# A change to a kernel

A Trainium2 kernel in Tile for eight cores. Each change is traced through the code before it is run; then its result is given, and at the end why.

## The inputs

From the reference program:

~~~python
D_MODEL = 1024
BATCH = 1
SEQ = 2048
DEPTH = 1
N_MEM = 256
GRID_W = 64
HEAD_DIM = 128
D_MIX = 2 * D_MODEL
A_WIDTH = D_MIX // 2
A_HEADS = A_WIDTH // HEAD_DIM
A_KV_HEADS = A_HEADS // 4
A_GROUP = A_HEADS // A_KV_HEADS
A_KV_WIDTH = A_KV_HEADS * HEAD_DIM
Q_BLOCK = 128
ROPE_AXIS_DIM = HEAD_DIM // 2
ROPE_THETA = 10000.0
B_WIDTH = D_MIX // 4
B_HEADS = B_WIDTH // HEAD_DIM
B_QKV_WIDTH = 3 * B_WIDTH
N_DIR = 2
CONV_K = 5
CHUNK = 64
M_WIDTH = D_MIX // 4
M_HEADS = M_WIDTH // HEAD_DIM
IN_WIDTHS = (A_WIDTH, A_KV_WIDTH, A_KV_WIDTH, B_QKV_WIDTH, N_DIR * B_HEADS, N_DIR * B_HEADS, M_WIDTH, D_MIX)
IN_WIDTH = A_WIDTH + 2 * A_KV_WIDTH + B_QKV_WIDTH + 2 * N_DIR * B_HEADS + M_WIDTH + D_MIX
EPS = 1e-6
kernel_name = "hybrid_parallel_axialgqa_gdeltanet_memxattn"
_drawn_inputs = setup_float32
def setup_float32(seed: int = 0) -> dict:
    key = jax.random.key(0)
    ks = jax.random.split(key, 16)
    f32 = jnp.float32
    nrm = lambda k, shp: jax.random.normal(k, shp, f32)
    dt = jnp.exp(jax.random.uniform(ks[8], (DEPTH, N_DIR, B_HEADS), f32, np.log(1e-3), np.log(1e-1)))
    return {
        "x": nrm(ks[0], (BATCH, SEQ, D_MODEL)),
        "mem": nrm(ks[1], (BATCH, N_MEM, D_MODEL)),
        "norm_pre_w": 1.0 + 0.02 * nrm(ks[2], (DEPTH, D_MODEL)),
        "w_in": nrm(ks[3], (DEPTH, D_MODEL, IN_WIDTH)) * D_MODEL ** -0.5,
        "q_norm_w": 1.0 + 0.02 * nrm(ks[4], (DEPTH, HEAD_DIM)),
        "k_norm_w": 1.0 + 0.02 * nrm(ks[5], (DEPTH, HEAD_DIM)),
        "conv_w": nrm(ks[6], (DEPTH, CONV_K, B_QKV_WIDTH)) * CONV_K ** -0.5,
        "a_log": jnp.log(jax.random.uniform(ks[7], (DEPTH, N_DIR, B_HEADS), f32, 1.0, 16.0)),
        "dt_bias": dt + jnp.log(-jnp.expm1(-dt)),
        "delta_norm_w": 1.0 + 0.02 * nrm(ks[9], (DEPTH, HEAD_DIM)),
        "mem_norm_w": 1.0 + 0.02 * nrm(ks[10], (DEPTH, D_MODEL)),
        "w_mem_kv": nrm(ks[11], (DEPTH, D_MODEL, 2 * M_WIDTH)) * D_MODEL ** -0.5,
        "w_out": nrm(ks[12], (DEPTH, D_MIX, D_MODEL)) * D_MIX ** -0.5,
        "norm_post_w": 1.0 + 0.02 * nrm(ks[13], (DEPTH, D_MODEL)),
    }
def setup_float32(seed=0):
    import zlib
    import numpy as np
    out = dict(_drawn_inputs(seed))
    spreads = {}
    factors = {'q_norm_w': 8.0,
     'k_norm_w': 8.0,
     'delta_norm_w': 3.708,
     'mem_norm_w': 8.0,
     'norm_post_w': 3.878}
    for name, (base, spread) in spreads.items():
        noise = np.random.default_rng([zlib.crc32(name.encode()), seed]).standard_normal(out[name].shape)
        drawn = base * np.exp(spread * noise) if base else spread * noise
        out[name] = __import__('jax').numpy.asarray(drawn.astype(out[name].dtype))
    for name, factor in factors.items():
        out[name] = (out[name] * factor).astype(out[name].dtype)
    return out
def setup_inputs():
    return {k: jnp.asarray(v).astype(jnp.bfloat16) for k, v in setup_float32(0).items()}
~~~

## The kernel

This version passes the check below. Parts that the changes do not touch are left out, as marked.

~~~python
import math
import ml_dtypes
import numpy as np
import concourse.bass as bass
from concourse import mybir
BF = mybir.dt.bfloat16
F32 = mybir.dt.float32
U16 = mybir.dt.uint16
ACT = mybir.ActivationFunctionType
ALU = mybir.AluOpType
AX = mybir.AxisListType
PSUM = bass.MemoryType.PSUM
GROUP = [list(range(8))]
S = 2048
D = 1024
TOK = 256
NT = 16
EPS = 1e-6
ALL = ("core_a", "core_b", "hbm")
C_MNEG, C_ID, C_BD, C_M5, C_M5T, C_M6T, C_INC = (128 * i for i in range(7))
C_IST = 896
C_MST = 928
C_ROT = 1088
C_SEL = 1216
C_D = 1232
C_W = 1234
def input_shard_spec():
    return {
        "x": (None, ALL, None),
        "w_mem_kv": (None, None, ALL),
        "a_log": (None, "hbm", ("core_a", "core_b")),
        "dt_bias": (None, "hbm", ("core_a", "core_b")),
    }
def _dir_table():
    tab = np.zeros((2, 128, C_W), np.float32)
    r = np.arange(128)
    for d in range(2):
        t = tab[d]
        row, col = r[:, None], r[None, :]
        before = (row < col) if d == 0 else (row > col)
        upto = before | (row == col)
        t[:, C_MNEG : C_MNEG + 128] = np.where(upto, 0.0, -30000.0)
        t[:, C_ID : C_ID + 128] = np.eye(128)
        t[:, C_BD : C_BD + 128] = (row // 32) == (col // 32)
        after = (row > col) if d == 0 else (row < col)
        def lev(l):
            return after & ((row >> l) != (col >> l)) & ((row >> (l + 1)) == (col >> (l + 1)))
        t[:, C_M5 : C_M5 + 128] = lev(5)
        t[:, C_M5T : C_M5T + 128] = lev(5).T
        t[:, C_M6T : C_M6T + 128] = lev(6).T
        t[:, C_INC : C_INC + 128] = upto
        for p in range(128):
            t[p, C_IST + p % 32] = 1.0
        for l in range(5):
            m = lev(l)[:32, :32]
            t[:, C_MST + 32 * l : C_MST + 32 * (l + 1)] = np.tile(m, (4, 1))
        for i in range(128):
            q = (i % 64) // 32
            if q == 0:
                t[i + 32, C_ROT + i] = -1.0
            else:
                t[i - 32, C_ROT + i] = 1.0
        for p in range(64):
            t[p, C_SEL + p // 4] = 1.0
        t[:, C_D] = d
        t[:, C_D + 1] = 1 - d
    return tab.reshape(256, C_W).astype(ml_dtypes.bfloat16)
def _rope_table():
    inv = 10000.0 ** (-np.arange(0, 64, 2, dtype=np.float64) / 64)
    tok = np.arange(S)
    ang = np.zeros((128, S))
    for d in range(128):
        pos = tok // 64 if d < 64 else tok % 64
        ang[d] = pos * inv[d % 32]
    out = np.zeros((8, 128, 2, TOK), np.float32)
    for c in range(8):
        a = ang[:, c * TOK : (c + 1) * TOK]
        out[c, :, 0] = np.cos(a)
        out[c, :, 1] = np.sin(a)
    return out.reshape(1024, 2 * TOK)
def kernel(tc, ins, outs):
    nc = tc.nc
    out = outs[0]
    pe, ve, sc, gp, sy = nc.tensor, nc.vector, nc.scalar, nc.gpsimd, nc.sync
    lowp = nc.allow_low_precision(reason="bf16 operands, fp32 accumulation")
    lowp.__enter__()
    x, mem, w_in = ins["x"], ins["mem"], ins["w_in"]
    dirt = nc.inline_tensor(_dir_table(), name="dirtab")
    ropet = nc.inline_tensor(_rope_table(), name="ropetab")
    pid_s = sy.partition_id()
    dir_a = sc.partition_id() % 2
    dir_p = pe.partition_id() % 2
    import contextlib
    es = contextlib.ExitStack()
    P = es.enter_context(tc.tile_pool(name="main", bufs=1))
    W = es.enter_context(tc.tile_pool(name="wts", bufs=5))
    T2 = es.enter_context(tc.tile_pool(name="tmp2", bufs=2))
    T1 = es.enter_context(tc.tile_pool(name="tmp1", bufs=1))
    T3 = es.enter_context(tc.tile_pool(name="tmp3", bufs=3))
    PS = es.enter_context(tc.tile_pool(name="ps", bufs=2, space=PSUM))
    pa_open = tc.tile_pool(name="pa", bufs=4, space=PSUM)
    PD = pa_open.__enter__()
    def behind(inst, others):
        for o in others:
            tc.add_manual_dep(
                inst.ins, o.ins.name, mybir.DependencyInfo(mybir.DependencyClass.NoSync, mybir.DependencyReason.DATA), reason="activation table order"
            )
        return inst
    early_ln, silus, late_ln, sends, mids, soft = [], [], [], [], [], []
    def acc(name="s"):
        return PS.tile([128, 1024], F32, name=name, tag="s")
    def after(inst, other):
        tc.add_manual_dep(inst.ins, other.ins.name, mybir.DependencyInfo(mybir.DependencyClass.Sync, mybir.DependencyReason.DATA), reason="load behind exchange")
    def wload(col, tick=None):
        t = W.tile([128, 8, 512], BF, name="w", tag="w")
        ld = sy.dma_start(out=t[:], in_=w_in[0].rearrange("(k p) c -> p k c", p=128)[:, :, col : col + 512])
        if tick is not None:
            after(ld, tick)
        return t
    sc.preload_act_table_set("natural_log_exp_and_others")
    xt = P.tile([128, 2, D], BF, name="xt", tag="xt4")
    for t in range(2):
        sy.dma_start(out=xt[:, t, :], in_=x[0, t * 128 : (t + 1) * 128, :])
    cb = P.tile([128, C_W], BF, name="cb")
    sy.dma_start(out=cb[:], in_=dirt[bass.ds((pid_s % 2) * 128, 128), :])
    vec = P.tile([128, 64], BF, name="vec")
    V_PRE, V_MEM, V_Q, V_K, V_DN, V_AL, V_DT, V_CW = 0, 8, 16, 17, 18, 19, 20, 24
    sc.dma_start(out=vec[:, V_PRE : V_PRE + 8], in_=ins["norm_pre_w"][0].rearrange("(k p) -> p k", p=128))
    wab = P.tile([128, 8, 16], BF, name="wab")
    sc.dma_start(out=wab[:], in_=w_in[0].rearrange("(k p) c -> p k c", p=128)[:, :, 3072:3088])
    wq_b = wload(1536)
    sy.dma_start(out=vec[:, V_MEM : V_MEM + 8], in_=ins["mem_norm_w"][0].rearrange("(k p) -> p k", p=128))
    for nm, c in (("q_norm_w", V_Q), ("k_norm_w", V_K), ("delta_norm_w", V_DN)):
        sy.dma_start(out=vec[:, c : c + 1], in_=ins[nm][0].rearrange("(p o) -> p o", o=1))
    sy.dma_start(out=vec[:, V_AL : V_AL + 1], in_=ins["a_log"][0].to_broadcast([128, 1]))
    sy.dma_start(out=vec[:, V_DT : V_DT + 1], in_=ins["dt_bias"][0].to_broadcast([128, 1]))
    wk_b = wload(2048)
    wv_b = wload(2560)
    cwv = ins["conv_w"][0].rearrange("t (s c) -> s c t", s=3)
    for s in range(3):
        sy.dma_start(
            out=vec[:, V_CW + 5 * s : V_CW + 5 * (s + 1)],
            in_=cwv[s, bass.ds((pid_s // 2) * 128, 128), :],
        )
    w_kv = wload(1024)
    w_z = []
    vf = P.tile([128, 64], F32, name="vf")
    ident = cb[:, C_ID : C_ID + 128]
    ones_bf = P.tile([128, 128], BF, name="ones_bf")
    ve.memset(ones_bf[:], 1.0)
    ones_f = P.tile([128, 128], F32, name="ones_f")
    gp.memset(ones_f[:], 1.0)
    dflag = P.tile([128, 2], F32, name="dflag")
    incf = P.tile([128, 128], F32, name="incf")
    epst = P.tile([128, 1], F32, name="epst")
    gp.memset(epst[:], EPS)
    mhalf = P.tile([128, 1], F32, name="mhalf")
    gp.memset(mhalf[:], -0.5)
    qkvp = P.tile([128, 3, S + 4], BF, name="qkvp", tag="q12")
    ve.memset(qkvp[:, :, 0:2], 0.0)
    ve.memset(qkvp[:, :, S + 2 : S + 4], 0.0)
    with tc.manual_schedule(engines={mybir.EngineType.PE}):
        warm = P.tile([128, 512], BF, name="warm", tag="h4")
        gp.memset(warm[:], 0.0)
        pwarm = acc("pwarm")
        for i in range(14):
            pe.matmul(pwarm[:, 0:512], lhsT=warm[:, 0:128], rhs=warm[:], start=True, stop=True)
        def norm_transpose(src, vcol, name, pool, tag):
            junk = T1.tile([128, D], BF, name="junk", tag="junk")
            ss = P.tile([128, 2], F32, name=name + "ss")
            for t in range(2):
                behind(sc.activation(junk[:], src[:, t, :], ACT.Square, accum_out=ss[:, t : t + 1]), mids[:1])
            rs = P.tile([128, 2], F32, name=name + "rs")
            gp.tensor_scalar(out=rs[:], in0=ss[:], scalar1=1.0 / D, scalar2=EPS, op0=ALU.mult, op1=ALU.add)
            gp.tensor_tensor(out=rs[:], in0=rs[:], in1=mhalf[:].to_broadcast([128, 2]), op=ALU.pow)
            xs = P.tile([128, 2, D], BF, name=name + "xs", tag="xs4")
            for t in range(2):
                ve.tensor_scalar(out=xs[:, t, :], in0=src[:, t, :], scalar1=rs[:, t : t + 1], scalar2=None, op0=ALU.mult)
            ht = P.tile([128, 8, TOK], BF, name=name + "ht", tag="h4" if name == "x" else "mh4")
            for b in range(2):
                tr = pool.tile([128, 4, TOK], BF, name="trx", tag=tag)
                for j in range(4):
                    for t in range(2):
                        k = b * 4 + j
                        pe.transpose(tr[:, j, t * 128 : (t + 1) * 128], xs[:, t, k * 128 : (k + 1) * 128], ident)
                for j in range(4):
                    k = b * 4 + j
                    if b == 0:
                        ve.tensor_scalar(out=ht[:, k, :], in0=tr[:, j, :], scalar1=vf[:, vcol + k : vcol + k + 1], scalar2=None, op0=ALU.mult)
                    else:
                        sc.activation(ht[:, k, :], tr[:, j, :], ACT.Copy, scale=vf[:, vcol + k : vcol + k + 1])
            return ht
        ve.tensor_copy(out=vf[:, 0:8], in_=vec[:, 0:8])
        hT = norm_transpose(xt, V_PRE, "x", PD, "d")
        def proj_T(ps, w, wc, start_col):
            for k in range(8):
                mm = pe.matmul(ps[:, start_col : start_col + TOK], lhsT=w[:, k, wc : wc + 128], rhs=hT[:, k, :], start=(k == 0), stop=(k == 7))
            return mm
        send1 = P.tile([128, 8, 768], BF, name="send1", tag="s12")
        sendab = P.tile([128, 8, 4], F32, name="sendab")
        pab = PD.tile([128, 32], F32, name="pab", tag="d")
        for t in range(2):
            for k in range(8):
                pe.matmul(pab[:, t * 16 : t * 16 + 16], lhsT=hT[:, k, t * 128 : (t + 1) * 128], rhs=wab[:, k, :], start=(k == 0), stop=(k == 7))
        for t in range(2):
            for ab in range(2):
# ... lines 207 to 210 left out
        abr = P.tile([128, 8, 4], F32, name="abr")
        with tc.collective(replica_groups=GROUP, shared_outs=[abr[:]], sems=1) as cc:
            (rsem,) = cc.sems
            i1 = cc.remote_dma_broadcast_einops(abr[:], sendab[:], remote_sem=rsem, rearrange="R p S f -> S p R f")
            cc.wait_inc(rsem, i1, acquire=[abr[:]])
        def exchange(a, b, stream):
            with tc.collective(replica_groups=GROUP, shared_outs=[qkvp[:, a:b]], sems=1, stream=stream) as cc:
                (rsem,) = cc.sems
                i2 = cc.remote_dma_broadcast_einops(
                    qkvp[:, a:b, 2 : S + 2],
                    send1[:, :, a * TOK : b * TOK].rearrange("p S (s f) -> p S s f", s=b - a),
                    remote_sem=rsem,
                    rearrange="R p S s f -> S p s (R f)",
                )
                cc.wait_inc(rsem, i2, acquire=[qkvp[:, a:b]])
        for s, wt in enumerate((wq_b, wk_b, wv_b)):
            if s == 2:
# ... lines 228 to 231 left out
            for hp in range(2):
                dst = send1[:, hp * 4 : hp * 4 + 4, s * TOK : (s + 1) * TOK].rearrange("p (h d) f -> p h d f", d=2)
                src = ps[:, hp * 512 : hp * 512 + 512].rearrange("p (h f) -> p h f", h=2).unsqueeze(2).to_broadcast([128, 2, 2, TOK])
                if hp == 0:
                    sc.copy(dst, src)
                else:
                    sends.append(ve.tensor_copy(out=dst, in_=src))
        behind(ve.tensor_copy(out=vf[:, 8:21], in_=vec[:, 8:21]), sends[:2])
# ... lines 240 to 243 left out
        memt = P.tile([128, 2, D], BF, name="memt", tag="m4")
        after(sy.dma_start(out=memt[:], in_=mem[0].rearrange("(t p) d -> p t d", p=128)), sends[2])
        wm = P.tile([128, 8, 128], BF, name="wm")
        after(sy.dma_start(out=wm[:], in_=ins["w_mem_kv"][0].rearrange("(k p) c -> p k c", p=128)), sends[2])
        rope = P.tile([128, 2, TOK], F32, name="rope", tag="r2")
        after(sy.dma_start(out=rope[:], in_=ropet[bass.ds(pid_s * 128, 128), :].rearrange("p (a b) -> p a b", a=2)), sends[2])
        def rope_consts(vcol, scale, name):
            wv = vf[:, vcol : vcol + 1]
            cs = P.tile([128, TOK], BF, name=name + "c")
            ve.tensor_scalar(out=cs[:], in0=rope[:, 0, :], scalar1=wv, scalar2=scale, op0=ALU.mult, op1=ALU.mult)
            rt = P.tile([128, 128], BF, name=name + "r")
            ve.tensor_scalar(out=rt[:], in0=cb[:, C_ROT : C_ROT + 128], scalar1=wv, scalar2=None, op0=ALU.mult)
            sn = P.tile([128, TOK], BF, name=name + "s")
            ve.tensor_scalar(out=sn[:], in0=rope[:, 1, :], scalar1=scale, scalar2=None, op0=ALU.mult)
            return cs, sn, rt
        rk_c = rope_consts(V_K, 1.0, "rk")
        rq_c = rope_consts(V_Q, 128.0**-0.5, "rq")
        def rope_raw(ps):
            raw = T2.tile([128, 512], BF, name="raw", tag="raw")
            ve.tensor_copy(out=raw[:], in_=ps)
            sq = T2.tile([128, 512], BF, name="sq", tag="sq")
            sc.activation(sq[:], ps, ACT.Square)
            return raw, sq
        def rope_norm(ps, prt, pss, consts, dst, en, early=None):
            cs, sn, rt = consts
            raw, sq = early or rope_raw(ps)
            pe.matmul(prt, lhsT=rt[:], rhs=raw[:], start=True, stop=True)
            pe.matmul(pss, lhsT=ones_bf[:], rhs=sq[:], start=True, stop=True)
            rb = T2.tile([128, 512], F32, name="rsb", tag="rsb")
            if en is ve:
                ve.tensor_scalar(out=rb[:], in0=pss, scalar1=1.0 / 128, scalar2=EPS, op0=ALU.mult, op1=ALU.add)
                ex = None
            else:
                behind(sc.activation(rb[:], pss, ACT.Ln, scale=1.0 / 128, bias=epst[:]), late_ln)
                ex = sc.activation(rb[:], rb[:], ACT.Exp, scale=-0.5)
            t1 = T2.tile([128, 512], F32, name="rt1", tag="rt1")
            v = lambda a: a.rearrange("p (h f) -> p h f", h=2)
            gp.tensor_tensor(out=v(t1[:]), in0=v(raw[:]), in1=cs[:].unsqueeze(1).to_broadcast([128, 2, TOK]), op=ALU.mult)
            t2 = T1.tile([128, 512], F32, name="rt2", tag="junk")
            ve.tensor_tensor(out=v(t2[:]), in0=v(prt), in1=sn[:].unsqueeze(1).to_broadcast([128, 2, TOK]), op=ALU.mult)
            gp.tensor_tensor(out=t1[:], in0=t1[:], in1=t2[:], op=ALU.add)
            if en is ve:
                return t1, rb
            en.tensor_tensor(out=dst, in0=t1[:], in1=rb[:], op=ALU.mult)
            return ex
        send2 = T2.tile([128, 1032], BF, name="send2", tag="pp")
        gp.memset(send2[:, 512:1032], 1.0)
# ... lines 291 to 298 left out
        def keys():
            return rope_norm(pk[:, 0:512], pk[:, 512:1024], pv[:, 512:1024], rk_c, send2[:, 0:512], ve)
        sendm = P.tile([128, 2, 130], BF, name="sendm")
        gp.memset(sendm[:], 1.0)
        abf = abr[:].rearrange("p r (t a) -> p a (r t)", a=2)
        abo = P.tile([128, 2, 16], F32, name="abo")
        abt = P.tile([128, 2, 16], F32, name="abt")
# ... lines 306 to 310 left out
        spx = P.tile([128, 2, 16], F32, name="spx")
        ve.tensor_scalar(out=spx[:, 0, :], in0=abo[:, 0, :], scalar1=vf[:, V_DT : V_DT + 1], scalar2=None, op0=ALU.add)
        ve.tensor_scalar(out=spx[:, 1, :], in0=abo[:, 1, :], scalar1=-1.0, scalar2=None, op0=ALU.mult)
        spa = P.tile([128, 2, 16], F32, name="spa")
# ... lines 315 to 318 left out
        eal = P.tile([128, 1], F32, name="eal")
        early_ln.append(sc.activation(eal[:], vf[:, V_AL : V_AL + 1], ACT.Exp))
        gt = P.tile([128, 16], F32, name="gt")
        ve.tensor_scalar(out=gt[:], in0=spa[:, 0, :], scalar1=eal[:], scalar2=-1.0, op0=ALU.mult, op1=ALU.mult)
        pg = PD.tile([128, 32], F32, name="pg", tag="d")
        pe.matmul(pg[:, 0:16], lhsT=incf[:], rhs=gt[:], start=True, stop=True)
        pe.matmul(pg[:, 16:32], lhsT=ones_f[:], rhs=gt[:], start=True, stop=True)
        gc = P.tile([128, 32], F32, name="gc")
        ve.tensor_copy(out=gc[:], in_=pg[:])
        dg = P.tile([128, 15, 128], BF, name="dg", tag="d4")
# ... lines 329 to 335 left out
        qs = P.tile([128, 3, S], BF, name="qs", tag="s12")
        slot_off = [(dir_a * (15 - 2 * t) + t) * 128 for t in range(NT)]
        def bank(i):
            return PD.tile([128, 2, 2, 128], F32, name="pc", tag="d")
# ... lines 340 to 350 left out
        sqd = P.tile([128, 2, S], BF, name="sqd", tag="e8")
        qk_silus = list(silus)
        qk_silus.append(behind(sc.activation(sqd[:, 1], qs[:, 1], ACT.Square), silus))
        cv = P.tile([128, 1024], F32, name="cv", tag="ge8")
        for a in range(5):
            src = qkvp[:, 2, a : a + 1024]
            wa = vf[:, V_CW + 10 + a : V_CW + 11 + a]
            if a == 0:
                behind(sc.activation(cv[:], src, ACT.Copy, scale=wa), qk_silus[:4])
            else:
                ve.scalar_tensor_tensor(out=cv[:], in0=src, scalar=wa, in1=cv[:], op0=ALU.mult, op1=ALU.add)
        for b in range(2):
# ... lines 363 to 374 left out
        for i in range(4):
            t = W.tile([128, 4, D], BF, name="w", tag="w")
            sy.dma_start(out=t[:], in_=ins["w_out"][0, i * 512 : (i + 1) * 512, :].rearrange("(k p) c -> p k c", p=128))
            w_o.append(t)
        npw = P.tile([128, D], BF, name="npw")
        sy.dma_start(out=npw[:], in_=ins["norm_post_w"][0:1, :].to_broadcast([128, D]))
        pqs = [acc("pq0")]
        for j in range(4):
# ... lines 383 to 388 left out
    kv = P.tile([128, 8, 1032], BF, name="kv")
    with tc.collective(replica_groups=GROUP, shared_outs=[kv[:]], sems=1, stream=1) as cc:
        (rsem,) = cc.sems
        i1 = cc.remote_dma_broadcast_einops(kv[:], send2[:], remote_sem=rsem, repeat="R p f -> S p R f")
        cc.wait_inc(rsem, i1, acquire=[kv[:]])
    pss = PD.tile([128, 32], F32, name="pss2", tag="d")
    ve.tensor_tensor(out=sqd[:, 0], in0=qs[:, 0], in1=qs[:, 0], op=ALU.mult)
# ... lines 396 to 399 left out
    lnr = P.tile([128, 32], F32, name="lnr")
# ... lines 401 to 403 left out
    crr = P.tile([128, 3, 16], F32, name="crr")
# ... lines 405 to 408 left out
    scl = P.tile([128, 5, 16], F32, name="scl")
# ... lines 410 to 413 left out
    sce = P.tile([128, 5, 16], F32, name="sce")
    mids.append(sc.activation(sce[:], scl[:], ACT.Exp))
    kt_s, r2_s, kb_s, dc_s, bv_s = (sce[:, i, :] for i in range(5))
    r2b = P.tile([128, 16], BF, name="r2b")
    ve.tensor_copy(out=r2b[:], in_=r2_s)
    rows = P.tile([128, 3, 16, 4], BF, name="rows")
# ... lines 420 to 423 left out
    prw = PD.tile([64, 3, 128], BF, name="prw", tag="d")
    for i in range(3):
        pe.transpose(prw[:, i, :], rows[:, i].rearrange("p t f -> p (t f)"), ident)
    r12 = P.tile([128, 256], BF, name="r12")
    gp.memset(r12[:], 0.0)
    ve.tensor_copy(out=r12[0:64, :], in_=prw[:, 1:3, :].rearrange("p a b -> p (a b)"))
    ltx = P.tile([128, 16, 128], BF, name="ltx", tag="d4")
    lt0 = P.tile([128, 128], BF, name="lt0")
# ... lines 432 to 442 left out
    E = P.tile([128, 16, 2, 128], BF, name="E", tag="e8")
    GE = P.tile([128, 16, 2, 128], BF, name="GE", tag="ge8")
    for tp in range(8):
        pe_t = PD.tile([128, 2, 2, 128], F32, name="pet", tag="d")
        for j in range(2):
            t = tp * 2 + j
            dst = pe_t[:, j].rearrange("p a b -> p (a b)")
            pe.matmul(dst, lhsT=ltx[:, t, :], rhs=r12[:], start=True, stop=False)
            pe.matmul(pe_t[:, j], lhsT=ident, rhs=mneg2.unsqueeze(1).to_broadcast([128, 2, 128]), start=False, stop=True)
        mids.append(sc.activation(E[:, tp * 2 : tp * 2 + 2], pe_t[:], ACT.Exp))
        pg_t = PD.tile([128, 2, 2, 128], F32, name="pgt", tag="d")
        for j in range(2):
            t = tp * 2 + j
            ts = slice(t * 128, (t + 1) * 128)
            pe.matmul(pg_t[:, j], lhsT=qs[:, 1, ts], rhs=qs[:, 0:2, ts], start=True, stop=True)
        ve.tensor_tensor(out=GE[:, tp * 2 : tp * 2 + 2], in0=pg_t[:], in1=E[:, tp * 2 : tp * 2 + 2], op=ALU.mult)
    pa_open.__exit__(None, None, None)
    qT = P.tile([128, 8, TOK], BF, name="qT")
    pqs.append(acc("pq0"))
    for j in range(4):
        proj_T(pqs[1], w_q[1], j * 128, j * TOK)
    for hb in range(2):
        early = [rope_raw(pqs[hb][:, h * 512 : h * 512 + 512]) for h in range(2)]
        for h in range(2):
            ph = acc("pq1")
            mids.append(
                rope_norm(
                    None, ph[:, 0:512], ph[:, 512:1024], rq_c, qT[:, hb * 4 + h * 2 : hb * 4 + h * 2 + 2, :].rearrange("p h f -> p (h f)"), gp, early[h]
                )
            )
    PO = es.enter_context(tc.tile_pool(name="po", bufs=1, space=PSUM))
    pd_open = tc.tile_pool(name="pd", bufs=2, space=PSUM)
    PD = pd_open.__enter__()
    mss = P.tile([128, 2], F32, name="mss")
    mxs_ = T2.tile([128, 2, D], BF, name="mxs", tag="pp")
    mjk = T1.tile([128, D], BF, name="mjk", tag="junk")
    for t in range(2):
        behind(sc.activation(mjk[:], memt[:, t, :], ACT.Square, accum_out=mss[:, t : t + 1]), mids)
    gp.tensor_scalar(out=mss[:], in0=mss[:], scalar1=1.0 / D, scalar2=EPS, op0=ALU.mult, op1=ALU.add)
    gp.tensor_tensor(out=mss[:], in0=mss[:], in1=mhalf[:].to_broadcast([128, 2]), op=ALU.pow)
    for t in range(2):
        gp.tensor_scalar(out=mxs_[:, t, :], in0=memt[:, t, :], scalar1=mss[:, t : t + 1], scalar2=None, op0=ALU.mult)
    q12 = P.tile([128, 3, 16, 128], BF, name="q12", tag="q12")
    LTbd, qhT, uu = q12[:, 0], q12[:, 1], q12[:, 2]
    kvb = P.tile([128, 2, 16, 128], BF, name="kvb", tag="e8")
    kbt, vbt = kvb[:, 0], kvb[:, 1]
    ktl = P.tile([128, 16, 128], BF, name="ktl", tag="d4")
    for q in range(4):
        ts = slice(q * 4, q * 4 + 4)
        ptr = PD.tile([128, 2, 4, 128], BF, name="ptr", tag="d")
        for j in range(4):
            t = q * 4 + j
            pe.transpose(ptr[:, 0, j, :], qs[:, 1, t * 128 : (t + 1) * 128], ident)
            pe.transpose(ptr[:, 1, j, :], qs[:, 2, bass.ds((dir_p * (15 - 2 * t) + t) * 128, 128)], ident)
        def bc(a):
            return a[:, ts].unsqueeze(2).to_broadcast([128, 4, 128])
        ve.tensor_tensor(out=kbt[:, ts], in0=ptr[:, 0], in1=bc(kb_s), op=ALU.mult)
        ve.tensor_tensor(out=ktl[:, ts], in0=ptr[:, 0], in1=bc(kt_s), op=ALU.mult)
        ve.tensor_tensor(out=vbt[:, ts], in0=ptr[:, 1], in1=bc(bv_s), op=ALU.mult)
    mixT = P.tile([128, 16, TOK], BF, name="mixT")
    pys = [None, None]
    LATE = 20
    mT = T2.tile([128, 8, TOK], BF, name="mT", tag="pp")
    kvm = P.tile([128, 8, 2, 130], BF, name="kvm")
    def memory_norm():
        free.remove("s")
        tr = PS.tile([128, 8, TOK], BF, name="trm", tag="s")
        held["trm"] = "s"
        for k in range(8):
            for t in range(2):
                pe.transpose(tr[:, k, t * 128 : (t + 1) * 128], mxs_[:, t, k * 128 : (k + 1) * 128], ident)
        for k in range(8):
            sc.activation(mT[:, k, :], tr[:, k, :], ACT.Copy, scale=vf[:, V_MEM + k : V_MEM + k + 1])
        give("trm")
    def memory_project():
        pm = slot("pm")
        for t in range(2):
            for k in range(8):
                pe.matmul(pm[:, t * 128 : (t + 1) * 128], lhsT=mT[:, k, t * 128 : (t + 1) * 128], rhs=wm[:, k, :], start=(k == 0), stop=(k == 7))
        sc.copy(sendm[:, :, 0:128], pm[:, 0:256].rearrange("p (a b) -> p a b", a=2))
        give("pm")
        with tc.collective(replica_groups=GROUP, shared_outs=[kvm[:]], sems=1, stream=2) as cc:
            (rsem,) = cc.sems
            i1 = cc.remote_dma_broadcast_einops(
                kvm[:].rearrange("p r a b -> p r (a b)"), sendm[:].rearrange("p a b -> p (a b)"), remote_sem=rsem, repeat="R p f -> S p R f"
            )
            cc.wait_inc(rsem, i1, acquire=[kvm[:]])
    def delta_out():
        obv = P.tile([128, 2, 4, TOK], F32, name="obv", tag="q12")
        ob, orv = obv[:, 0], obv[:, 1]
        r3 = rec3[:].rearrange("p (h d) f -> p h d f", d=2)
        ve.tensor_tensor(out=ob, in0=r3[:, :, 0, :], in1=r3[:, :, 1, :], op=ALU.add)
        yield
        osq = T2.tile([128, 4, TOK], BF, name="osq", tag="fin")
        sc.activation(osq[:], ob, ACT.Square)
        yield
        ps = slot("pob")
        for b in range(2):
            pe.matmul(ps[:, b * 512 : (b + 1) * 512], lhsT=ones_bf[:], rhs=osq[:, 2 * b : 2 * b + 2].rearrange("p h f -> p (h f)"), start=True, stop=True)
        sc.activation(orv.rearrange("p h f -> p (h f)"), ps[:], ACT.Ln, scale=1.0 / 128, bias=epst[:])
        give("pob")
        yield
        sc.activation(orv, orv, ACT.Exp, scale=-0.5)
        yield
        ve.scalar_tensor_tensor(out=ob, in0=ob, scalar=vf[:, V_DN : V_DN + 1], in1=orv, op0=ALU.mult, op1=ALU.mult)
        ve.tensor_tensor(out=mixT[:, 8:12, :], in0=ob, in1=gz[:, 8:12, :], op=ALU.mult)
    def project(qt, blocks):
        if pys[qt] is None:
            py = slot(f"py{qt}")
            pys[qt] = [py[:, 0:512], py[:, 512:1024]]
        for c in range(2):
            for b in blocks:
                pe.matmul(
                    pys[qt][c],
                    lhsT=mixT[:, b, qt * 128 : (qt + 1) * 128],
                    rhs=w_o[b // 4][:, b % 4, c * 512 : (c + 1) * 512],
                    start=(b == 0),
                    stop=(b == (11 if qt == 0 else 7)),
                )
    def emit(qt):
        ss = T2.tile([128, 2], F32, name="oss", tag="oss")
        junk = T1.tile([128, 2, 512], BF, name="ojk", tag="junk")
        for c in range(2):
            sc.activation(junk[:, c], pys[qt][c], ACT.Square, accum_out=ss[:, c : c + 1])
        rs = T2.tile([128, 1], F32, name="ors", tag="ors")
        ve.tensor_tensor(out=rs[:], in0=ss[:, 0:1], in1=ss[:, 1:2], op=ALU.add)
        sc.activation(rs[:], rs[:], ACT.Ln, scale=1.0 / D, bias=epst[:])
        sc.activation(rs[:], rs[:], ACT.Exp, scale=-0.5)
        yo = T2.tile([128, D], F32, name="yo", tag="pp")
        fin = T2.tile([128, D], BF, name="fin", tag="fin")
        for c in range(2):
            cs = slice(c * 512, (c + 1) * 512)
            ve.scalar_tensor_tensor(out=yo[:, cs], in0=pys[qt][c], scalar=rs[:], in1=npw[:, cs], op0=ALU.mult, op1=ALU.mult)
            ve.tensor_tensor(out=fin[:, cs], in0=yo[:, cs], in1=x2[:, qt, cs], op=ALU.add)
            ev = P.tile([128, 8, 512], BF, name=f"ev{qt}{c}", tag="e8" if c == 0 else "ge8")
            with tc.collective(replica_groups=GROUP, shared_outs=[ev[:]], sems=1, stream=1 + c) as cc:
                (rsem,) = cc.sems
                i1 = cc.remote_dma_broadcast_einops(ev[:], fin[:, cs], remote_sem=rsem, repeat="R p f -> S p R f")
                cc.wait_inc(rsem, i1, acquire=[ev[:]])
            sy.dma_start(out=ov[qt, :, :, cs], in_=ev[:])
    free = ["s", "s"]
    held = {}
    def slot(name):
        kind = free.pop(0)
        t = acc(name) if kind == "s" else PX.tile([128, 1024], F32, name=name, tag="x")
        held[name] = kind
        return t
    def give(name):
        free.append(held.pop(name))
    mqT = P.tile([128, 4, TOK], BF, name="mqT", tag="w2")
    mkT = P.tile([128, 4, 256], BF, name="mkT", tag="r2")
    gz = P.tile([128, 16, TOK], BF, name="gz")
    def memory_queries():
        ps = slot("mq")
        for j in range(4):
            proj_T(ps, w_mq, j * 128, j * TOK)
        sc.activation(mqT[:].rearrange("p h f -> p (h f)"), ps[:], ACT.Copy, scale=128.0**-0.5)
        give("mq")
    def memory_keys():
        ps = slot("mk")
        for h in range(4):
            for mt in range(2):
                pe.matmul(ps[:, h * 256 + mt * 128 : h * 256 + (mt + 1) * 128], lhsT=kvm[:, h, mt, 0:128], rhs=ident, start=True, stop=True)
        sc.copy(mkT[:].rearrange("p h f -> p (h f)"), ps[:])
        give("mk")
    def gate(i):
        b, half = i // 2, i % 2
        ps = PO.tile([128, 1024], F32, name=f"z{i}", tag="po")
        for j in range(2):
            proj_T(ps, w_z[b], half * 256 + j * 128, j * TOK)
        sc.copy(gz[:, 2 * i : 2 * i + 2, :].rearrange("p h f -> p (h f)"), ps[:, 0:512])
    def squash():
        for b in (0, 1, 3, 2):
            gb = gz[:, 4 * b : 4 * b + 4, :].rearrange("p h f -> p (h f)")
            sg = T1.tile([128, 1024], F32, name="sg", tag="sg")
            sc.activation(sg[:], gb, ACT.Exp, scale=-1.0)
            yield
            sc.activation(sg[:], sg[:], ACT.Ln, bias=1.0)
            yield
            sc.activation(sg[:], sg[:], ACT.Exp, scale=-1.0)
            gp.tensor_tensor(out=gb, in0=gb, in1=sg[:], op=ALU.mult)
            yield
    groups = [("a", 0, 0), ("a", 0, 1), ("a", 1, 0), ("m", 0, 3), ("m", 1, 3), ("a", 1, 1)]
    peaks = [(n, r) for n, g in enumerate(groups) for r in range(8 if g[0] == "a" else 1)]
    steps = peaks[:19] + [(3, 0)] + peaks[19:22] + [(4, 0)] + peaks[22:24] + peaks[26:]
    peaks = peaks[:25] + peaks[26:30] + [(4, 0)] + peaks[30:]
    mxs = [P.tile([128, 4, 2], F32, name=f"mx{n}") for n in range(6)]
    biases = [None] * 6
    shifts = {}
    SHIFT = (27, 28, 31, 32)
    parts = [None] * len(steps)
    accs = [None] * 6
    heads = [None] * 6
    def maxima(i):
        n, j = peaks[i]
        kind, qt, g = groups[n]
        qsl = slice(qt * 128, (qt + 1) * 128)
        ps = slot(f"mx{i}")
        nm = T2.tile([128, 4], BF, name="nma", tag="nma") if kind == "m" or j == 7 else None
        if kind == "m":
            for h in range(4):
                pe.matmul(ps[:, h * 256 : (h + 1) * 256], lhsT=mqT[:, h, qsl], rhs=mkT[:, h, :], start=True, stop=True)
            ve.tensor_reduce(out=nm[:], in_=ps[:].rearrange("p (h m) -> p h m", h=4), axis=AX.X, op=ALU.max, negate=True)
        else:
            h, c = j // 2, j % 2
            for k in range(2):
                r = 4 * c + 2 * k
                pe.matmul(
                    ps[:, k * 512 : (k + 1) * 512].rearrange("p (r f) -> p r f", r=2),
                    lhsT=qT[:, g * 4 + h, qsl],
                    rhs=kv[:, r : r + 2, g * 256 : (g + 1) * 256],
                    start=True,
                    stop=True,
                )
            ve.tensor_reduce(out=mxs[n][:, h, c : c + 1], in_=ps[:], axis=AX.X, op=ALU.max)
            if nm is not None:
                ve.tensor_reduce(out=nm[:], in_=mxs[n][:], axis=AX.X, op=ALU.max, negate=True)
        give(f"mx{i}")
        if nm is not None:
            biases[n] = P.tile([128, 4, 128], BF, name=f"bia{n}", tag=f"bia{(0, 1, 0, 2, 2, 1)[n]}")
            ve.tensor_tensor(
                out=biases[n][:], in0=ident.unsqueeze(1).to_broadcast([128, 4, 128]), in1=nm[:].unsqueeze(2).to_broadcast([128, 4, 128]), op=ALU.mult
            )
    def spread(n):
        ps = slot(f"sp{n}")
        pe.matmul(ps[:, 0:512].rearrange("p (h f) -> p h f", h=4), lhsT=ones_bf[:], rhs=biases[n][:], start=True, stop=True)
        shifts[n] = P.tile([128, 4, 128], BF, name=f"shf{n}", tag="m4")
        sc.copy(shifts[n][:].rearrange("p h f -> p (h f)"), ps[:, 0:512])
        give(f"sp{n}")
    def weights(i):
        n, r = steps[i]
        kind, qt, g = groups[n]
        qsl = slice(qt * 128, (qt + 1) * 128)
        ps = slot(f"st{i}")
        for t in range(2):
            dst = ps[:, t * 512 : (t + 1) * 512].rearrange("p (h f) -> p h f", h=4)
            if kind == "m":
                for h in range(4):
                    pe.matmul(dst[:, h], lhsT=mkT[:, h, t * 128 : (t + 1) * 128], rhs=mqT[:, h, qsl], start=(h == 0), stop=False)
            else:
                pe.matmul(dst, lhsT=kv[:, r, g * 256 + t * 128 : g * 256 + (t + 1) * 128], rhs=qT[:, g * 4 : g * 4 + 4, qsl], start=True, stop=i in SHIFT)
            if i not in SHIFT:
                pe.matmul(dst, lhsT=ones_bf[:], rhs=biases[n][:], start=False, stop=True)
        if i in SHIFT:
            sv = ps[:].rearrange("p (t f) -> p t f", t=2)
            ve.tensor_tensor(out=sv, in0=sv, in1=shifts[n][:].rearrange("p h f -> p (h f)").unsqueeze(1).to_broadcast([128, 2, 512]), op=ALU.add)
        parts[i] = T3.tile([128, 2, 4, 128], BF, name="pT", tag="pT")
        sc.activation(parts[i][:].rearrange("p t h f -> p (t h f)"), ps[:], ACT.Exp)
        give(f"st{i}")
    def values(i):
        n, r = steps[i]
        kind, qt, g = groups[n]
        last = kind == "m" or r == 7
        if r == 0:
            if kind == "a":
                accs[n] = PO.tile([128, 2, 2, 256], F32, name="po", tag="po")
            else:
                accs[n] = slot(f"po{n}")[:].rearrange("p (a b f) -> p a b f", a=2, b=2)
        for t in range(2):
            for h in range(4):
                v0 = 512 + (t * 2 + g) * 130
                pe.matmul(
                    accs[n][:, h // 2, h % 2, 0:129],
                    lhsT=parts[i][:, t, h, :],
                    rhs=kvm[:, 4 + h, t, 0:129] if kind == "m" else kv[:, r, v0 : v0 + 129],
                    start=(r == 0 and t == 0 and h % 2 == 0),
                    stop=(last and t == 1 and h % 2 == 1),
                )
        if last:
            po = (accs[n][:] if kind == "a" else accs[n]).rearrange("p a b f -> p (a b) f")
            rinv = T2.tile([128, 4], F32, name="rinv", tag="rinv")
            ve.reciprocal(out=rinv[:].unsqueeze(2), in_=po[:, :, 128:129])
            heads[n] = T2.tile([128, 4, 128], BF, name="hd", tag="hd")
# ... lines 716 to 718 left out
    def close(n):
        _, qt, g = groups[n]
        qsl = slice(qt * 128, (qt + 1) * 128)
        pr = slot(f"cl{n}")
        for h in range(4):
            pe.matmul(pr[:, h * 128 : (h + 1) * 128], lhsT=heads[n][:, h, :], rhs=ident, start=True, stop=True)
        ve.tensor_tensor(
            out=mixT[:, g * 4 : g * 4 + 4, qsl], in0=pr[:, 0:512].rearrange("p (h f) -> p h f", h=4), in1=gz[:, g * 4 : g * 4 + 4, qsl], op=ALU.mult
        )
        give(f"cl{n}")
# ... lines 729 to 732 left out
    LEAD = 9
# ... lines 734 to 762 left out
    x3 = P.tile([128, 3, 16, 32], BF, name="x3", tag="xt4")
    Xst, XTs, Yn = x3[:, 0], x3[:, 1], x3[:, 2]
    Xbd = P.tile([128, 16, 128], BF, name="Xbd", tag="m4")
    XTb = P.tile([128, 16, 128], BF, name="XTb", tag="xs4")
# ... lines 767 to 769 left out
    def expand(dst, src, t0, n, engines):
        for b, en in enumerate(engines):
            pb = slice(32 * b, 32 * b + 32)
            (sc.copy if en is sc else ve.tensor_copy)(out=dst[pb, t0 : t0 + n, 32 * b : 32 * b + 32], in_=src[pb, t0 : t0 + n])
    for l in range(5):
        msk = cb[:, C_MST + 32 * l : C_MST + 32 * (l + 1)].bitcast(U16)
        for h in range(2):
# ... lines 777 to 779 left out
            py = PD.tile([128, 8, 32], F32, name="py", tag="d")
# ... lines 781 to 785 left out
            else:
                pz = PD.tile([128, 8, 32], F32, name="pz", tag="d")
# ... lines 788 to 792 left out
            if l == 4:
                expand(Xbd, Xst, t0, 8, (sc, sc, sc, sc))
    with tc.manual_schedule(engines={mybir.EngineType.PE, mybir.EngineType.Activation, mybir.EngineType.DVE}):
        memory_queries()
        for i in range(4):
# ... lines 798 to 808 left out
    Y5 = P.tile([128, 16, 128], BF, name="Y5", tag="mh4")
# ... lines 810 to 812 left out
    def grp():
        return PD.tile([128, 4, 128], F32, name="pgrp", tag="d")
    for lev in (5, 6):
        for q in range(4):
# ... lines 817 to 827 left out
            for j in range(4):
                pe.matmul(pz[:, j, :], lhsT=Y5[:, q * 4 + j, :], rhs=XTb[:, q * 4 + j, :], start=True, stop=True)
            ve.copy_predicated(XTb[:, ts], m5t if lev == 5 else m6t, pz[:])
    wtok = P.tile([128, 16, 128], BF, name="wtok", tag="mh4")
    MT = P.tile([128, 16, 128], BF, name="MT", tag="xt4")
    for q in range(4):
        ts = slice(q * 4, q * 4 + 4)
        pq = PD.tile([128, 4, 128], F32, name="pq", tag="d")
# ... lines 836 to 858 left out
        ve.tensor_tensor(out=qhT[:, ts], in0=qhT[:, ts], in1=pw[:], op=ALU.subtract)
    with tc.manual_schedule(engines={mybir.EngineType.PE, mybir.EngineType.Activation, mybir.EngineType.DVE}):
        for i in range(0, 8):
            step(i)
    send3 = P.tile([128, S], BF, name="send3", tag="e8")
    st_f = [P.tile([128, 128], F32, name=f"stf{i}") for i in range(2)]
    st = P.tile([128, 16, 128], BF, name="st", tag="mh4")
    gp.memset(st_f[0][:], 0.0)
    gp.memset(st[:, 0], 0.0)
    for t in range(NT):
        sf, sfn = st_f[t % 2], st_f[(t + 1) % 2]
        if t < NT - 1:
            p3 = PD.tile([128, 128], F32, name="p3", tag="d")
# ... lines 872 to 884 left out
    rec3 = P.tile([128, 8, TOK], BF, name="rec3", tag="s12")
    with tc.collective(replica_groups=GROUP, shared_outs=[rec3[:]], sems=1) as cc:
        (rsem,) = cc.sems
        i1 = cc.remote_dma_broadcast_einops(rec3[:], send3[:].rearrange("p (S f) -> p S f", S=8), remote_sem=rsem, rearrange="R p S f -> S p R f")
        cc.wait_inc(rsem, i1, acquire=[rec3[:]])
    pd_open.__exit__(None, None, None)
    PX = es.enter_context(tc.tile_pool(name="px", bufs=1, space=PSUM))
    x2 = P.tile([128, 2, D], BF, name="x2", tag="xt4")
    sy.dma_start(out=x2[:], in_=x[0].rearrange("(t p) d -> p t d", p=128))
    ov = out[0].rearrange("(r q p) d -> q p r d", r=8, q=2)
    with tc.manual_schedule(engines={mybir.EngineType.PE, mybir.EngineType.Activation, mybir.EngineType.DVE}):
        for i in range(8, 34):
            step(i)
# ... lines 898 to 906 left out
~~~

## The check

Each version is built for the chip and then run in the instruction-level simulator with its race detector on. The run must end, and the outputs must be finite and agree with the reference within bounds. A version can fail by a data race, a semaphore race, a deadlock, NaN or inf, wrong values, a read of memory that it has not written, or a refusal by the build. The simulator fills memory that was never written with NaN and refuses most reads of bytes that still belong to an earlier tile. Tile gives a tile its slot at its first write; tiles of one tag take their slots in the order in which the code first writes them, while other ready work may be reordered; a deadlock over slots is found when the kernel is built.

## Change 1, to the kernel above

~~~diff
--- before.py
+++ after.py
@@ -3,6 +3,8 @@
 import numpy as np
 import concourse.bass as bass
 from concourse import mybir
+from concourse.libnrt import PhysicalAddress, logical_to_physical_core_id
+from concourse.replica_groups import get_dma_mask_from_physical
 BF = mybir.dt.bfloat16
 F32 = mybir.dt.float32
 U16 = mybir.dt.uint16
@@ -78,6 +80,11 @@
         out[c, :, 0] = np.cos(a)
         out[c, :, 1] = np.sin(a)
     return out.reshape(1024, 2 * TOK)
+def _root(arm):
+    here = arm.logical - arm.logical % 8
+    root = logical_to_physical_core_id(here)
+    masks = [get_dma_mask_from_physical(logical_to_physical_core_id(here + r), root) for r in range(8)]
+    return PhysicalAddress.from_phys(root), masks[arm.logical % 8], sum(bin(m).count("1") for m in masks)
 def kernel(tc, ins, outs):
     nc = tc.nc
     out = outs[0]
@@ -570,16 +577,31 @@
         sc.activation(rs[:], rs[:], ACT.Exp, scale=-0.5)
         yo = T2.tile([128, D], F32, name="yo", tag="pp")
         fin = T2.tile([128, D], BF, name="fin", tag="fin")
+        evs = [P.tile([128, 8, 512], BF, name=f"ev{qt}{c}", tag="e8" if c == 0 else "ge8") for c in range(2)]
         for c in range(2):
             cs = slice(c * 512, (c + 1) * 512)
             ve.scalar_tensor_tensor(out=yo[:, cs], in0=pys[qt][c], scalar=rs[:], in1=npw[:, cs], op0=ALU.mult, op1=ALU.mult)
             ve.tensor_tensor(out=fin[:, cs], in0=yo[:, cs], in1=x2[:, qt, cs], op=ALU.add)
-            ev = P.tile([128, 8, 512], BF, name=f"ev{qt}{c}", tag="e8" if c == 0 else "ge8")
-            with tc.collective(replica_groups=GROUP, shared_outs=[ev[:]], sems=1, stream=1 + c) as cc:
-                (rsem,) = cc.sems
-                i1 = cc.remote_dma_broadcast_einops(ev[:], fin[:, cs], remote_sem=rsem, repeat="R p f -> S p R f")
-                cc.wait_inc(rsem, i1, acquire=[ev[:]])
-            sy.dma_start(out=ov[qt, :, :, cs], in_=ev[:])
+            if qt == 0:
+                with tc.collective(replica_groups=GROUP, shared_outs=[evs[c][:]], sems=1, stream=1 + c) as cc:
+                    (rsem,) = cc.sems
+                    i1 = cc.remote_dma_broadcast_einops(evs[c][:], fin[:, cs], remote_sem=rsem, repeat="R p f -> S p R f")
+                    cc.wait_inc(rsem, i1, acquire=[evs[c][:]])
+                sy.dma_start(out=ov[qt, :, :, cs], in_=evs[c][:])
+        if qt == 1:
+            with tc.collective(replica_groups=GROUP, shared_outs=[e[:] for e in evs], sems=2, stream=1) as cc:
+                for arm in tc.SwitchCoreId([mybir.EngineType.Pool], n=128):
+                    root, mask, total = _root(arm)
+                    r = arm.logical % 8
+                    for c in range(2):
+                        cc.remote_dma(
+                            evs[c][:, r, :], fin[:, c * 512 : (c + 1) * 512], remote_sem=cc.sems[c], pid=root.pnc, routing_id=root.rid, dma_engine_mask=mask
+                        )
+                    if r == 0:
+                        for c in range(2):
+                            cc.wait_inc(cc.sems[c], total, acquire=[evs[c][:]])
+            for c in range(2):
+                sy.dma_start(out=ov[qt, :, :, c * 512 : (c + 1) * 512], in_=evs[c][:])
     free = ["s", "s"]
     held = {}
     def slot(name):
~~~

### Trace

1. Hunks, in order.
   - Imports: adds `PhysicalAddress`, `logical_to_physical_core_id`, `get_dma_mask_from_physical`.
   - New helper `_root(arm)`: returns the address of the core with `logical % 8 == 0`, this core's engine mask towards it, and the popcount of all eight masks.
   - `emit`: both `ev{qt}{c}` tiles are now created ahead of the `c` loop, as `evs`. Tags are still `e8` and `ge8`, shape [128, 8, 512] BF.
   - `emit`, `qt == 0`: the broadcast, its wait and its store remain, indented under the condition.
   - `emit`, `qt == 1`: two broadcasts become one collective with two semaphores on stream 1. Each core sends two slices to the root, only `r == 0` waits, and two stores on the `sy` queue follow outside the arms.

2. Does creating `evs` early move a slot claim? Tile gives a tile its slot at its first write, and the first writes are still inside the collectives.
   - For `qt = 0` the order is `ev00` in `e8`, then `ev01` in `ge8`.
   - For `qt = 1` it is `ev10` in `e8`, then `ev11` in `ge8`.
   - Pool `main` has `bufs=1`, so `ev10` takes over the bytes of `ev00` and `ev11` those of `ev01`. Each waits for the earlier store.
   - The sizes stay 8 × 512 × 2 = 8192 bytes per partition. No space question arises.

3. Are the slices of the new send the right shapes?
   - `evs[c][:, r, :]` is [128, 512] bf16.
   - `fin[:, c * 512 : (c + 1) * 512]` is also [128, 512] bf16; c=0 gives 0:512 and c=1 gives 512:1024.
   - The old `repeat="R p f -> S p R f"` put source R at index R of the receiver, and the new `r` does the same. Core 0 fills row 0, core 3 row 3, core 7 row 7. On the root, all eight rows of both halves get written.
   - `ov[qt, :, :, cs]` is [128, 8, 512], which agrees. No wrong layout appears on the root.

4. Are `fin` and its producers complete before the send?
   - The `c` loop runs for both values before `if qt == 1`. `yo` and `fin` columns 0:512 and 512:1024 are written by `ve` ahead of the collective in the code, and `fin` is an ordinary Tile operand.
   - The dependency on DVE is Tile's to synchronise. That closes the source side.

5. Can the root's wait fall short or hang?
   - `total` adds the popcounts of eight masks, and each core issues one transfer per `cc.sems[c]`. With mask popcounts m0 to m7, semaphore 0 is asked for m0+...+m7, and semaphore 1 likewise.
   - The Trainium skill says each participating engine's last descriptor raises the semaphore by one, after that engine's data, and that only the full count means all landed. For a local HWDGE copy the sequencer fills the remainder up to 16.
   - For a masked remote copy the skill does not say whether a remainder is added. A count of one per selected engine is consistent with the formula, so no fault is shown here.
   - Two semaphores serve the two halves, so neither half's early completions can meet the other's wait. That closes a semaphore race between halves.

6. Is the wait present on every core that later reads the tile? The lines are:
   - `if r == 0:` then `cc.wait_inc(cc.sems[c], total, acquire=[evs[c][:]])`
   - after the collective, with no condition on the core: `sy.dma_start(out=ov[qt, :, :, c * 512 : (c + 1) * 512], in_=evs[c][:])`

   Arms by hand:
   - Arm 0 sends its two rows to itself, then waits and acquires both tiles.
   - Arm 3 computes `here = logical - 3`, takes the root as target, sends `fin` into the root's row 3 twice, skips the wait and ends.
   - Arm 7 does the same with row 7.

   On cores 1 to 7 the block therefore holds no `acquire` for `evs[0]` or `evs[1]`.

7. Who writes `ev10` and `ev11` on cores 1 to 7?
   - Every `cc.remote_dma` carries `pid=root.pnc, routing_id=root.rid`, and `_root` returns the same core for every arm of a group. No send addresses any other core's SBUF.
   - The removed broadcast, `repeat="R p f -> S p R f"`, sent to every S. Its replacement sends to S = 0 only.
   - No `memset` or copy into `evs` exists among the changed lines.
   - So on seven cores these tiles get no byte, while the store reads all 8192 bytes per partition of each.

8. What do those bytes hold there?
   - For `e8` the previous owner is `ev00`, filled by the broadcast of `qt = 0` and stored to `ov[0]`. For `ge8` it is `ev01`.
   - After the hand-over, `ev10` has no write of its own on core 3, and the bytes still belong to `ev00`. The simulator refuses a read of that kind.
   - If it did not refuse, core 3 would write the first token half's result into `ov[1]`: finite, but wrong in half of that core's output.
   - NaN from untouched memory is not what sits there, since these slots were filled before.

9. Could Tile's bookkeeping hide this?
   - `shared_outs=[e[:] for e in evs]` names both tiles on all cores, so scheduling sees the collective as their producer and orders the store behind it.
   - That supplies an order, not data. On cores 1 to 7 nothing inside the collective delivers bytes locally.
   - It does close the suspicion of a race between the store and an incoming write there, since no write comes in.

10. On the root, can a sender overwrite `ev00` before its store finishes?
    - `ev10` shares that slot, and the collective announces the tiles as `shared_outs`. Receiver readiness belongs to the collective, whose ready signals peers wait for.
    - The root takes part with the same declaration as before, so no changed line removes that handshake.

11. Remaining places.
    - The `SwitchCoreId` arms run on Pool, which can issue DMAs, and both operands are in SBUF.
    - One collective on stream 1 replaces those on streams 1 and 2. All cores enter it once, since `qt` is a Python value.
    - The callers of `emit` are left out, and the order inside it does not depend on them.
    - No crossbar transpose is printed that would meet the remote writes.

12. Weighing. The root path looks whole: eight rows, two separate semaphores, a wait ahead of each store. The certain fault, independent of schedule, is on cores 1 to 7: two stores read `ev10` and `ev11`, which nothing writes there and whose slots still hold `ev00` and `ev01`. The refused read is met before any comparison of values. A pass would need the reads on non-root cores to be tolerated and their output ignored. The semaphore total is a lesser doubt. The forecast is a read of another tile's data.

Verdict before the run: it reads memory that it has not written, or goes out of bounds (chance of passing: 21 in 100).

### Result

The version read memory that it had not written, or went out of bounds.

~~~text
concourse.bass_interp.WorkerFailure: Worker process crashed during simulation: 2 (exit code 1), 3 (exit code 1), 4 (exit code 1), 5 (exit code 1), 6 (exit code 1), 7 (exit code 1), 8 (exit code 1)
Worker 2 raised RuntimeError: Attempt to read data for sbuf tensor ev10_2831 (id: 208) accessed memory that's potentially conflicting with
- ev00_2681 (line 580, id: 194)
(The other workers' errors are in this exception's `raised`, and on stderr.)
~~~

## Trying a fix

Steps 6 to 8 found this: workers 2 to 8 are the cores with `r` from 1 to 7, where the store reads `ev10` while the `e8` bytes still belong to `ev00`. The twin store of `ev11` needs the same cure: only the root may read and store.

~~~diff
--- before.py
+++ after.py
@@ -601,6 +601,8 @@
                         for c in range(2):
                             cc.wait_inc(cc.sems[c], total, acquire=[evs[c][:]])
-            for c in range(2):
-                sy.dma_start(out=ov[qt, :, :, c * 512 : (c + 1) * 512], in_=evs[c][:])
+            for arm in tc.SwitchCoreId([mybir.EngineType.Pool], n=128):
+                if arm.logical % 8 == 0:
+                    for c in range(2):
+                        gp.dma_start(out=ov[qt, :, :, c * 512 : (c + 1) * 512], in_=evs[c][:])
     free = ["s", "s"]
     held = {}
~~~

Only the root now reads `ev10` and `ev11`, after both declared totals, so the refused read disappears. The slots, sends and counts stay. The larger risk is that cores 1 to 7 leave `ov[1]` unwritten: if the check compares every core's output, the values fail there. Smaller risks are the arms without instructions and the masked totals, which the crash may have hidden. The first risk alone keeps the odds near even. Chance of passing: 46 in 100.

The patched version passed the check.

The run confirms that the refused read is gone and that `total` and the arms without stores pass; the patched version was not run on a chip. It cures the fault; the last stores also move from `sy` to `gp`, into the arms of a switch on Pool. On cores 1 to 7, `ov[1]` stays unwritten, which the check accepts. The try's "only the root may read and store" is too strong: sending rows to every core would also supply the read.

## Why change 1 failed

The deciding rule, that most reads of bytes that still belong to an earlier tile are refused, is stated in the check. In the earlier kernel the removed `repeat="R p f -> S p R f"` broadcast filled every receiver before its store. Without a cure, on a chip, the other cores would be expected to store old bytes into their `ov[1]`. Whether that harms depends on whose `out` counts, which the printed code does not show (not run).

The trace in hindsight. Steps 7 and 8 decided it. Step 6 is right that arms 1 to 7 hold no `acquire`, but that alone is not the fault: a store after the join waits for the largest count announced in any arm, and the join pads the others up to it. The patched version lacks `acquire` there too. Step 1, where "only `r == 0` waits", and step 6, where arm 0 "then waits", are inexact: `cc.wait_inc` executes nothing there by default, it only declares the count that the later store of the acquired tile waits for.

Step 5's doubt about `total` is not met by this failure, and the patched version passes with the same sends and `total`. In step 8, what core 3 would write into `ov[1]` is not run. Step 10 rested on the collective's readiness handshake, which is not printed. The trace named no second fault, and the passing run shows none.

To carry over. When a broadcast to all cores becomes a send to one root, check that every core which still reads the received tile gets its bytes in another way, or confine the reads to the root. A declared `shared_outs` and a padded count order the read but bring no bytes.
